# A change to a kernel

A Trainium2 kernel in raw Bass. Each change is traced through the code before it is run; then its result is given, and at the end why.

## The inputs

From the reference program:

~~~python
D_MODEL = 1024
BATCH = 1
SEQ = 512
DEPTH = 2
DEC_BATCH = 8
DEC_SEQ = 4
PAST_LEN = 1024
PAGE_SIZE = 128
N_A_LAYERS = DEPTH // 2
N_B_LAYERS = DEPTH - N_A_LAYERS
CHUNK = 128
A_WIDTH = 3 * D_MODEL // 4
A_GROUPS = 4
A_GROUP_DIM = A_WIDTH // A_GROUPS
MEM_TOKENS = 256
MEM_HEADS = 4
MEM_HEAD_DIM = 64
MEM_WIDTH = MEM_HEADS * MEM_HEAD_DIM
HEAD_DIM = 64
NSA_HEADS = A_WIDTH // HEAD_DIM
NSA_KV_HEADS = 4
GQA_GROUP = NSA_HEADS // NSA_KV_HEADS
NSA_WIDTH = NSA_HEADS * HEAD_DIM
KV_WIDTH = NSA_KV_HEADS * HEAD_DIM
N_BRANCH = 3
CMP_BLOCK = 32
CMP_STRIDE = 16
CMP_RATIO = CMP_BLOCK // CMP_STRIDE
CMP_HIDDEN = 2 * HEAD_DIM
SEL_BLOCK = 64
SEL_TOPK = 16
WINDOW = 512
SEL_Q_BLOCK = 32
ROPE_THETA = 500000.0
ROPE_DIM = HEAD_DIM // 4
D_FF = 4 * D_MODEL
DEEPNORM_ALPHA = (2.0 * DEPTH) ** 0.25
DEEPNORM_BETA = (8.0 * DEPTH) ** -0.25
LN_EPS = 1e-5
NEG = -1e30
FORCE_BONUS = 1e4
kernel_name = "yoco_gmlp_nsa_memory_decoder_step"
~~~

The reference program's inputs, by name, type and shape:

~~~text
x_prompt: float32 [1, 512, 1024]
x_sample: float32 [8, 4, 1024]
cache_cmp_kv: float32 [80, 128, 2, 4, 64]
cache_slc_kv: float32 [80, 128, 2, 4, 64]
cache_win_kv: float32 [8, 512, 2, 4, 64]
cache_mem_kv: float32 [2, 8, 256, 2, 4, 64]
page_table: int32 [8, 8]
mem_prompt: float32 [1, 256, 1024]
w_in_a: float32 [1, 1024, 1792]
ln_v_g: float32 [1, 768]
ln_v_b: float32 [1, 768]
w_spatial: float32 [1, 4, 128, 128]
b_spatial: float32 [1, 4, 128]
w_out_a: float32 [1, 1024, 1024]
w_in_b: float32 [1, 1024, 1060]
w_out_b: float32 [1, 1024, 1024]
w_kv_shared: float32 [1024, 1536]
cmp_pe: float32 [32, 2, 64]
w_phi1: float32 [32, 2, 64, 128]
w_phi2: float32 [2, 128, 64]
w_mem_kv: float32 [2, 1024, 512]
ln1_g: float32 [2, 1024]
ln1_b: float32 [2, 1024]
ln2_g: float32 [2, 1024]
ln2_b: float32 [2, 1024]
w_up: float32 [2, 1024, 4096]
w_down: float32 [2, 4096, 1024]
~~~

## The kernel

This version passes the check below. Parts that the changes do not touch are left out, as marked.

~~~python
from contextlib import ExitStack
import numpy as np
import concourse.bass as bass
from concourse import mybir
F32 = mybir.dt.float32
F32R = mybir.dt.float32r
I32 = mybir.dt.int32
ACT = mybir.ActivationFunctionType
ALU = mybir.AluOpType
AX = mybir.AxisListType.X
P = 128
D = 1024
# ... lines 13 to 21 left out
HD = 64
NH, NG, GQ = 12, 4, 3
FF = 4096
MEM = 256
PAST, PAGE = 1024, 128
STRIDE = 16
NSTR = PAST // STRIDE
# ... lines 29 to 33 left out
SCALE = HD ** -0.5
NEG = -1e30
QROWS = NG * GQ * DEC
C_ID, C_ONE, C_CAUS, C_CMP, C_VAL = 0, 128, 256, 768, 896
# ... lines 38 to 40 left out
SLOT = 2048
# ... lines 42 to 107 left out
def build(nc, w, o, scratch):
    with ExitStack() as ctx:
# ... lines 110 to 118 left out
        def sem(name):
            return ctx.enter_context(nc.semaphore(name))
        ps = ctx.enter_context(nc.psum_tensor("ps", [P, 8, 512], F32))
# ... lines 122 to 140 left out
        lnp = sb("lnp", [P, 76])
        kc_s = sb("kc_s", [P, NB, 2, NSTR])
        vc_s = sb("vc_s", [NSTR, NB, NG * HD])
        pe_bias = sb("pe_bias", [P, 2])
# ... lines 145 to 159 left out
        xc_hi = sb("xc_hi", [P, 2 * 8 * 512], F32R, at=addr["arena"])
        xc_lo = sb("xc_lo", [P, 2 * 8 * 512], F32R, at=addr["arena"] + 4 * 8192)
        phi_hi = sb("phi_hi", [P, 2 * SLOT], F32R, at=addr["resid"])
        phi_lo = sb("phi_lo", [P, 2 * SLOT], F32R, at=addr["sum1"])
        phi_raw = sb("phi_raw", [P, 2 * SLOT], F32, at=addr["w_raw"])
        small_rows = sb("small_rows", [P, 2 * NB * QROWS], F32, at=addr["q_bd"])
# ... lines 166 to 171 left out
        ident = cst[:, C_ID:C_ID + P]
        ones = cst[:, C_ONE:C_ONE + P]
        def region(t, at, *shape, parts=P):
            n = int(np.prod(shape))
            v = t[0:parts, at:at + n]
            names = "abcd"[:len(shape)]
            if len(shape) == 1:
                return v
            return v.rearrange(f"p ({' '.join(names)}) -> p {' '.join(names)}",
                               **{x: s for x, s in zip(names[:-1], shape[:-1])})
        stage_end = sem("stage_end")
        consts_in = sem("consts_in")
# ... lines 184 to 197 left out
        def meet(eng, stage):
            eng.drain().then_inc(stage_end, 1)
            eng.wait_ge(stage_end, 4 * (stage + 1))
# ... lines 201 to 229 left out
        def split_lo(dve, s1, par, n):
            dve.wait_ge(hi_ready, s1)
            nc.vector.tensor_tensor(w_lo[:, par, 0:n], w_raw[:, par, 0:n], w_hi[:, par, 0:n].bitcast(F32),
                                    ALU.subtract).then_inc(split_ready, 1)
        def act_split(act, s):
            if s < N_SLOTS:
                split_hi(act, s % 2, loaded(s), tiles_through(s - 2) if s >= 2 else None, slot_n(s))
# ... lines 237 to 309 left out
        def act_square(act, src, par, ready, ready_at, ln, step, cols=slice(0, TOK)):
# ... lines 311 to 313 left out
        def pool_sums(pool, src, par, ready, ready_at, ln, step, cols=slice(0, TOK)):
# ... lines 315 to 325 left out
        def pe_ln_first(pe):
            for b, v, done in ((4, sum1, sum1_done), (6, sum2, sum2_done)):
                pe.wait_ge(done, sums_at(0) + KA)
# ... lines 329 to 331 left out
        def pe_ln_half(pe, j, half):
            steps = LN_STEPS[j + 1] - (0 if half else TAIL[j])
            for b, v, done in ((4, sum1, sum1_done), (6, sum2, sum2_done)):
                pe.wait_ge(done, sums_at(j + 1) + steps)
# ... lines 336 to 342 left out
        def act_std(act, n, cols):
            act.wait_ge(var_ready, n)
            nc.scalar.activation(tmp[:, 0, cols], tmp[:, 0, cols], ACT.Sqrt, bias=cst[:, C_EPS:C_EPS + 1]).then_inc(std_ready, 1)
        def dve_var(dve, n, used, n_feat, cols, banks):
# ... lines 347 to 350 left out
            nc.vector.scalar_tensor_tensor(out=tmp[:, 0, cols].rearrange("p (h t) -> p h t", t=HALF), in0=ps[:, banks, 0:HALF],
                                           scalar=1.0 / n_feat, in1=tmp[:, 1, cols].rearrange("p (h t) -> p h t", t=HALF),
                                           op0=ALU.mult, op1=ALU.subtract).then_inc(var_ready, 1)
# ... lines 354 to 430 left out
        def act_norm(act, j, half, m):
            cols = cols_of(half)
            act.wait_ge(scaled, KA + half_no(j, half) + m + 1)
            nc.scalar.activation(x_tile(x_hi, m)[:, cols] if j < 3 else resid[:, m, cols], resid[:, m, cols], ACT.Identity,
                                 bias=lnp[:, 16 * j + 8 + m:16 * j + 9 + m]).then_inc(ln_hi, 1)
        def act_tail(act, j):
# ... lines 437 to 443 left out
            if nxt is not None:
                act_split(act, nxt)
# ... lines 446 to 450 left out
            if nxt is not None:
                act_split(act, nxt + 1)
# ... lines 453 to 459 left out
            if j < 3:
                for m in range(KD):
                    act.wait_ge(ln_lo, half_no(j, 1) + m + 1)
                    r = resid[:, m, cols_of(1)]
                    nc.scalar.activation(r, r, ACT.Identity, bias=lnp[:, 16 * j + 8 + m:16 * j + 9 + m]).then_inc(ln_whole, 1)
        def pool_tail(pool, j):
# ... lines 466 to 468 left out
            for half in range(2):
                pool.wait_ge(mean_ready, stat_no(j, half))
                for m in range(KD):
                    r = resid[:, m, cols_of(half)]
                    nc.gpsimd.tensor_tensor(r, r, mean[:, cols_of(half)], ALU.subtract).then_inc(centred, 1)
# ... lines 474 to 476 left out
            if j < 3:
                for m in range(KD):
                    pool.wait_ge(ln_lo, half_no(j, 0) + m + 1)
                    r = resid[:, m, cols_of(0)]
                    nc.gpsimd.tensor_scalar(r, r, lnp[:, 16 * j + 8 + m:16 * j + 9 + m], None, ALU.add).then_inc(ln_whole, 1)
        def dve_norm(dve, j, half, between=None):
            cols = cols_of(half)
            for m in range(KD + 2):
                if m == 4 and between is not None:
                    between()
                if m < KD:
                    r = resid[:, m, cols]
                    dve.wait_ge(centred, KA + half_no(j, half) + m + 1)
                    nc.vector.scalar_tensor_tensor(out=r, in0=r, scalar=lnp[:, 16 * j + m:16 * j + m + 1],
                                                   in1=rstd[:, cols], op0=ALU.mult, op1=ALU.mult).then_inc(scaled, 1)
                if m >= 2 and j < 3:
                    n = m - 2
                    dve.wait_ge(ln_hi, half_no(j, half) + n + 1)
                    nc.vector.scalar_tensor_tensor(out=x_tile(x_lo, n)[:, cols], in0=resid[:, n, cols],
                                                   scalar=lnp[:, 16 * j + 8 + n:16 * j + 9 + n],
                                                   in1=x_tile(x_hi, n)[:, cols].bitcast(F32), op0=ALU.add,
                                                   op1=ALU.subtract).then_inc(ln_lo, 1)
# ... lines 499 to 521 left out
        def each(eng, count, body, last_apart, first_apart=False):
            if first_apart:
                body(0, True, False)
            with eng.Fori(int(first_apart), count - 1 if last_apart else count) as i:
# ... lines 526 to 616 left out
        def dve_mlp(dve, l):
            for h in range(2):
                s0, t0, q0 = MLP_W[l] + 16 * h, MLP_T[l] + 24 * h, 32 * l + 16 * h
                def up(i, first, last):
                    for e in range(2):
                        if not (first and e == 0):
                            split_lo(dve, s0 + e + 2 + 2 * i, (s0 + e + 1) % 2, SLOT)
                        for n in range(2):
# ... lines 625 to 628 left out
                            nc.vector.tensor_tensor(h_lo[:, j, :], sq[:, n:n + 1, :], h_hi[:, j, :].bitcast(F32),
                                                    ALU.subtract).then_inc(h_lo_ready, 1)
# ... lines 631 to 692 left out
        small_in = sem("small_in")
        pages_in = sem("pages_in")
        phi1_in = sem("phi1_in")
        phi1_b_in = sem("phi1_b_in")
        cmp_in = [sem("cmp_in_even"), sem("cmp_in_odd")]
        rows_ready = sem("rows_ready")
        turned = sem("turned")
        turned_act = sem("turned_act")
        turned_dve = sem("turned_dve")
        params_turned = sem("params_turned")
        params_read = sem("params_read")
        hidden = sem("hidden")
        gelued = sem("gelued")
        blocks = sem("blocks")
        blocks_read = sem("blocks_read")
        phi_hi_ready = sem("phi_hi_ready")
# ... lines 709 to 714 stand in the diff
        def phi_tiles(t):
            return t[:, :].rearrange("p (l c n) -> p l c n", c=2, n=P)
        def xc_group(t, c, s):
            at = 4096 * c + 512 * s
            return t[:, at:at + 512]
        def load_phi1(eng, dst, done):
            for e in range(2):
# ... lines 722 to 733 stand in the diff
                    src = w["cmp_pe"].rearrange("(l e) c d -> e c l d", e=2)[e, c]
                    sp.dma_start(pe_rows[16 * c:16 * c + 16, HD * e:HD * e + HD], src).then_inc(small_in, 16)
            row = 0
            for l in range(2):
                for name in ("ln1_g", "ln1_b", "ln2_g", "ln2_b"):
                    sp.dma_start(ln_rows[row:row + 8, :], w[name][l].rearrange("(k p) -> k p", p=P)).then_inc(small_in, 16)
                    row += 8
            for name in ("ln_v_g", "ln_v_b"):
                sp.dma_start(ln_rows[row:row + KA, :], w[name][0].rearrange("(k p) -> k p", p=P)).then_inc(small_in, 16)
# ... lines 743 to 751 stand in the diff
                sp.dma_start(pages_s[:, b:b + 1], bass.AP(pt.tensor, pt.offset + 8 * b, [[1, 8], [0, 16], [1, 1]])
                             ).then_inc(pages_in, 16)
        N_SMALL = 16 * (8 + 2 + 4 + 2)
        PHI1_ONCE = 16 * 4
        cmp_rows_dram = w["cache_cmp_kv"].rearrange("n (a s) c h d -> (n a) (s c h d)", s=STRIDE)
        def pool_stage0(pool):
            pool.wait_ge(rows_ready, 1)
# ... lines 759 to 768 stand in the diff
                                             bass.IndirectOffsetOnAxis(rows_c[:, q:q + 1], 0)).then_inc(cmp_in[q % 2], 16)
        def turn_read(n):
            if n < 64:
                return turned_dve, n + 1
            return (turned_dve, 64 + (n - 64) // 2 + 1) if n % 2 == 0 else (turned_act, 64 + (n - 64) // 2 + 1)
        def pe_turn_group(pe, raw, n, n_str, first_wait):
            c, s = n // 8 % 2, n % 8
            at = raw[0:n_str, 0:STRIDE * ROW].rearrange("p (s e x) -> p s e x", s=8, e=2)
            if n - 4 >= first_wait:
# ... lines 778 to 784 stand in the diff
            c, s = n // 8 % 2, n % 8
# ... lines 786 to 794 stand in the diff
                    act.wait_ge(hidden, n // 8 - 1)
                act.wait_ge(turned, n + 1)
                for src, hi, _ in turn_views(n):
                    ins = nc.scalar.activation(hi, src, ACT.Copy)
                ins.then_inc(turned_act, 1)
        def dve_turn_lo(dve, n0, n1):
            for n in range(n0, n1):
                if n % 8 == 0 and n >= 16:
                    dve.wait_ge(hidden, n // 8 - 1)
                dve.wait_ge(turned_act, n + 1)
                for src, hi, lo in turn_views(n):
                    ins = nc.vector.tensor_tensor(lo, src, hi.bitcast(F32), ALU.subtract)
                ins.then_inc(turned_dve, 1)
        def pe_hidden_split(pe, q, c, between):
            if q:
                pe.wait_ge(gelued, 2 * (q - 1) + c + 1)
# ... lines 811 to 820 stand in the diff
                between(s)
        def act_gelu_split(act, q, c):
            act.wait_ge(hidden, 2 * q + c + 1)
# ... lines 824 to 832 stand in the diff
                for s in range(8):
                    n = 64 + 8 * c + s
                    if n % 2 != (who == "act"):
                        continue
                    eng.wait_ge(turned, n + 1)
                    for e in range(2):
                        for hp in range(2):
                            src = ps[HD * hp:HD * hp + HD, 2 + n % 4, 64 * e:64 * (e + 1)].rearrange("p (g n) -> p g n", g=2)
                            to = dst[HD * e:HD * e + HD, c, s, :].rearrange("p (g h n) -> p g h n", g=2, h=2)[:, :, hp, :]
                            ins = nc.scalar.activation(to, src, ACT.Copy) if who == "act" else nc.vector.tensor_copy(to, src)
                    ins.then_inc(turned_act if who == "act" else turned_dve, 1)
        def pe_compress_hidden(pe, q, src, wts, n0, n_seq, n_str):
            for c in range(2):
# ... lines 846 to 848 left out
                cols = NG * n_seq * n_str
                out = ps[:, 6 + c, 0:cols]
                out1 = out.rearrange("p (a n) -> p a n", n=n_str)[:, :, 0:n_str - 1]
# ... lines 852 to 854 left out
                for s in range(8):
                    nxt = src[:, c, s, :].rearrange("p (a n) -> p a n", n=n_str)[:, :, 1:n_str]
# ... lines 857 to 859 left out
        def act_compress_gelu(act, q, dst, cols, cs=(0, 1)):
            for c in cs:
# ... lines 862 to 864 left out
                nc.scalar.activation(dst[:, c, 0:cols], ps[:, 6 + c, 0:cols], ACT.Gelu_apprx_tanh,
                                     bias=pe_bias[:, c:c + 1]).then_inc(gelued, 1)
        def pe_compress_out(pe, q, src, n_seq, n_str):
            pe.wait_ge(gelued, 2 * q + 2)
            if q:
                pe.wait_ge(blocks_read, q)
            per = n_seq * n_str
            for h in range(NG):
                e, pr = h % 2, h // 2
                nc.tensor.matmul(ps[HD * e:HD * e + HD, 0, pr * per:(pr + 1) * per], phi2[:, 0, :],
                                 src[:, 0, h * per:(h + 1) * per], start=True, stop=True)
            for b in range(n_seq):
                for h in range(NG):
                    at = h * per + b * n_str
                    mm = nc.tensor.matmul(ps[0:n_str, 1, (b * NG + h) * HD:(b * NG + h + 1) * HD],
# ... lines 880 to 958 stand in the diff
                                            ALU.mult, ALU.add).then_inc(rows_ready, 1)
                    dve_split(dve, 0)
                    dve_split(dve, 1)
                if q:
                    dve.wait_ge(blocks, q)
                    b = 2 * (q - 1)
                    nc.vector.tensor_copy(kc_s[:, b:b + 2, :, :].rearrange("p b g n -> p g b n"),
# ... lines 966 to 971 stand in the diff
        x_read = sem("x_read")
        x_hi_ready = sem("x_hi_ready")
        mem_hi_ready = sem("mem_hi_ready")
        operands_ready = sem("operands_ready")
        x_rows = region(xalt, 0, 5, D)
        m_rows = region(xalt, 5 * D, 2, D)
        m_hi, m_lo = h_lo[:, 0:4, :].rearrange("p a t -> p (a t)"), h_lo[:, 4:8, :].rearrange("p a t -> p (a t)")
        m_hi, m_lo = [x[:, 0:2048].rearrange("p (k m) -> p k m", m=MEM) for x in (m_hi, m_lo)]
        mkv = region(arena, 13184, 2, 2, 512)
        def pool_stage1(pool):
            pool.wait_ge(turned, 48)
# ... lines 983 to 987 left out
        def pe_stage1(pe):
            pe.wait_ge(rows_in, 48)
            for n in range(14):
                if n >= 4:
                    pe.wait_ge(x_read, n - 3)
                for k in range(4):
# ... lines 994 to 1000 left out
                    mm = nc.tensor.transpose(ps[:, 4 + n % 4, k * m:(k + 1) * m], src, ident[0:m, 0:m])
# ... lines 1002 to 1007 left out
        def act_stage1(act):
# ... lines 1009 to 1013 left out
            for s in range(W_MEM, W_MEM + 4):
                if s:
                    act_split(act, s + 1)
# ... lines 1017 to 1028 left out
        def dve_stage1(dve):
            for n in range(14):
# ... lines 1031 to 1037 left out
                else:
                    dve.wait_ge(mem_hi_ready, n - 9)
                    cols = slice((n - 10) // 2 * P, ((n - 10) // 2 + 1) * P)
                    ins = nc.vector.tensor_tensor(m_lo[:, k:k + 4, cols], bank.rearrange("p (k m) -> p k m", k=4),
                                                  m_hi[:, k:k + 4, cols].bitcast(F32), ALU.subtract)
# ... lines 1043 to 1046 left out
            for s in range(W_MEM, W_MEM + 5):
                if s >= 2:
                    dve_split(dve, s)
                if s in (W_MEM + 2, W_MEM + 3):
                    k = s - W_MEM - 2
                    dve.wait_ge(x_hi_ready, k + 1)
                    nc.vector.tensor_tensor(x3(x_lo)[:, 4 * k:4 * k + 4, :], resid[:, 4 * k:4 * k + 4, :],
                                            x3(x_hi)[:, 4 * k:4 * k + 4, :].bitcast(F32), ALU.subtract)
# ... lines 1055 to 1058 left out
        ATT_SIGNALS = ("scored", "max_ready", "exp_done", "weight", "normed", "turned", "pt_act", "pt_dve", "summed", "hi", "lo")
# ... lines 1060 to 1064 left out
        def att_totals(att):
            n, events = len(att["items"]), events_before(att, len(att["items"]))
            owners = [event_reader(att, ev)[0] for ev in range(events)]
            return {**{k: n for k in ("scored", "max_ready", "exp_done", "weight", "normed")}, "turned": events,
                    "pt_act": owners.count("act"), "pt_dve": owners.count("dve"), "summed": len(att["jobs"]),
                    "hi": len(att["outs"]), "lo": len(att["outs"])}
# ... lines 1071 to 1077 left out
        def wait_copied(eng, att, sm, ev):
            who, v = event_reader(att, ev)
            eng.wait_ge(*after(sm, "pt_act" if who == "act" else "pt_dve", v))
        def pt_place(att, job, parts=P):
# ... lines 1082 to 1084 left out
        def pe_att(pe, att, sm):
            items, jobs = att["items"], att["jobs"]
            done = 0
            for n in range(len(items) + SUM_LAG):
# ... lines 1089 to 1110 left out
                if 0 <= v < len(items):
                    u, ev = items[v], events_before(att, v)
                    pe.wait_ge(*after(sm, "normed", v + 1))
                    if u["block"]:
                        for i in range(NQT):
                            if ev + i >= 2:
                                wait_copied(pe, att, sm, ev + i - 2)
                            for r in range(GQ):
                                at = 32 * (GQ * i + r)
                                mm = nc.tensor.transpose(ps[0:32, 6 + (ev + i) % 2, r * P:(r + 1) * P],
                                                         att["pc"][:, at:at + 32], ident)
                            mm.then_inc(sm["turned"], 1)
                    else:
                        if ev >= 2:
                            wait_copied(pe, att, sm, ev - 2)
                        for c in range(0, u["n"], P):
                            mm = nc.tensor.transpose(ps[:, 6 + ev % 2, c:c + P], att["p"][:, v % 5, c:c + P], ident)
                        mm.then_inc(sm["turned"], 1)
                while done < len(jobs) and jobs[done]["due"] == n - SUM_LAG:
                    j = jobs[done]
                    out = ps[HD * j["e"]:HD * j["e"] + HD, j["out"] % 2, 0:P * j["tiles"]]
                    if j["first"] and j["out"] >= 2:
                        pe.wait_ge(*after(sm, "lo", j["out"] - 1))
# ... lines 1134 to 1136 left out
                    else:
                        for t in range(j["tiles"]):
                            wait_copied(pe, att, sm, events_before(att, j["due"] - t))
                        pt = pt_place(att, done)
# ... lines 1141 to 1145 left out
                    done += 1
        def att_copy(eng, who, att, sm, v):
            u, ev = att["items"][v], events_before(att, v)
            for i in range(NQT if u["block"] else 1):
                if event_reader(att, ev + i)[0] != who:
                    continue
                eng.wait_ge(*after(sm, "turned", ev + i + 1))
                bank = ps[:, 6 + (ev + i) % 2, :]
                if u["block"]:
                    if u["free_at"]:
                        eng.wait_ge(*after(sm, "summed", u["free_at"] + 3 * i))
                    dst, src = att["ptc"][:, i, :], bank[0:32, 0:GQ * P]
                else:
                    if u["free_at"]:
                        eng.wait_ge(*after(sm, "summed", u["free_at"]))
# ... lines 1161 to 1166 left out
        def act_att(act, att, sm, before):
            items, outs, done = att["items"], att["outs"], 0
            for n in range(len(items) + SUM_LAG + 1):
# ... lines 1170 to 1173 left out
                if n < len(items):
# ... lines 1175 to 1178 left out
                    else:
                        if n >= 5:
                            act.wait_ge(*after(sm, "turned", events_before(att, n - 4)))
                        nc.scalar.activation(att["p"][:, n % 5, 0:u["n"]], ps[:, 2 + n % 4, 0:u["n"]], ACT.Exp,
                                             bias=stat[:, 4 + r:5 + r], scale=SCALE if u["mask"] is None else -1.0,
                                             accum_out=stat[:, 8 + r:9 + r]).then_inc(sm["exp_done"], 1)
                while done < len(outs) and outs[done]["due"] == n - SUM_LAG - 1:
                    x = outs[done]
                    act.wait_ge(*after(sm, "summed", x["jobs"]))
                    src = ps[HD * x["e"]:HD * x["e"] + HD, done % 2, 0:x["cols"]]
                    nc.scalar.activation(x["hi"], src.rearrange("p (a t) -> p a t", a=x["hi"].shape[1]),
                                         ACT.Copy).then_inc(sm["hi"], 1)
                    done += 1
        def dve_att(dve, att, sm, before):
# ... lines 1193 to 1195 left out
            items, outs, done = att["items"], att["outs"], 0
            for n in range(len(items) + SUM_LAG + 2):
# ... lines 1198 to 1217 left out
                if n < len(items):
# ... lines 1219 to 1222 left out
                    if u["block"]:
                        pc3 = att["pc"].rearrange("p (a n) -> p a n", n=32)
                        if u["turned"]:
                            dve.wait_ge(*after(sm, "turned", u["turned"]))
# ... lines 1227 to 1233 left out
                        nc.vector.tensor_tensor(pc3, pc3, strided(att["pc_st"][:, 0:1], (1, 12), (0, 32)),
                                                ALU.subtract).then_inc(sm["max_ready"], 1)
                    elif u["mask"] is None:
# ... lines 1237 to 1247 left out
                while done < len(outs) and outs[done]["due"] == n - SUM_LAG - 2:
                    x = outs[done]
                    dve.wait_ge(*after(sm, "hi", done + 1))
                    src = ps[HD * x["e"]:HD * x["e"] + HD, done % 2, 0:x["cols"]]
                    nc.vector.tensor_tensor(x["lo"], src.rearrange("p (a t) -> p a t", a=x["hi"].shape[1]),
                                            x["hi"].bitcast(F32), ALU.subtract).then_inc(sm["lo"], 1)
                    done += 1
        def pool_att(pool, att, sm):
            for n, u in enumerate(att["items"]):
# ... lines 1257 to 1261 left out
                else:
                    pr = att["p"][:, n % 5, 0:u["n"]]
                    one = stat[:, 12 + n % 4:13 + n % 4]
                    if u["gate"] is None:
                        ins = nc.gpsimd.tensor_scalar(pr, pr, one, None, ALU.mult)
                    else:
                        ins = nc.gpsimd.tensor_scalar(pr, pr, one, u["gate"], ALU.mult, ALU.mult)
                    ins.then_inc(sm["normed"], 1)
        def no_prep(eng, n):
# ... lines 1271 to 1273 left out
        def dve_samples(dve, k0, times):
            dve.wait_ge(samples_hi, times)
            nc.vector.tensor_tensor(x3(x_lo)[:, k0:KD, SEQ:TOK], o_s[:, k0:KD, :],
                                    x3(x_hi)[:, k0:KD, SEQ:TOK].bitcast(F32), ALU.subtract)
        def mem_sems(name):
            return {k: sem(f"{name}_{k}") for k in
                    ("k_in0", "k_in1", "v_in", "q_ready", "turned", "kt_ready", "scored", "max_ready", "exp_done", "normed",
                     "p_turned", "pt_ready", "summed", "merged")}
        def pool_mem_key(pool, l, M, sm, b):
            kv = w["cache_mem_kv"][l].rearrange("b (p s) c h d -> b p s (c h d)", s=2)
            if b >= 2:
                pool.wait_ge(sm["turned"], M["past"]["turned"] + b - 1)
# ... lines 1286 to 1296 left out
        def pe_mem(pe, M, sm):
# ... lines 1298 to 1305 left out
            for b in range(NB):
# ... lines 1307 to 1309 left out
                for tt in range(2):
                    for s in range(2):
                        mm = nc.tensor.transpose(ps[:, 4 + b % 2, (2 * tt + s) * P:(2 * tt + s + 1) * P],
                                                 M["k"][:, b % 2, s, tt * P:(tt + 1) * P], ident)
                mm.then_inc(sm["turned"], 1)
# ... lines 1315 to 1318 left out
            for s in range(2):
                mm = nc.tensor.transpose(ps[:, 6, s * P:(s + 1) * P], M["p"][:, s * P:(s + 1) * P], ident)
# ... lines 1321 to 1330 left out
            for x in range(2 * NB):
                mm = nc.tensor.transpose(ps[:, 7, 8 * x:8 * x + 8], M["sums"][:, x * P:(x + 1) * P], ident[0:8, 0:8])
            mm.then_inc(sm["p_turned"], 1)
        def act_mem(act, M, sm):
            for b in range(NB):
                act.wait_ge(sm["turned"], M["past"]["turned"] + b + 1)
# ... lines 1337 to 1428 left out
        def pool_stage2(pool):
# ... lines 1430 to 1445 left out
            for m in range(KA):
                nc.gpsimd.tensor_tensor(v_t[:, m, :], v_t[:, m, :], mean[:, :], ALU.subtract).then_inc(centred, 1)
# ... lines 1448 to 1457 left out
        def pe_stage2(pe):
# ... lines 1459 to 1502 left out
            pe.wait_ge(ua["lo"], 4)
            pe_mem(pe, MA, mem_a)
            meet(pe, 2)
        def act_stage2(act):
            for s in range(W_INA, W_INA + 7):
                act_split(act, s + 1)
                for n in range(2):
# ... lines 1510 to 1513 left out
                    nc.scalar.activation(halves(dst), pair(t), ACT.Gelu_apprx_tanh if x < 2 * KA else ACT.Copy).then_inc(read_act, 1)
# ... lines 1515 to 1518 left out
            for m in range(KA):
                act.wait_ge(scaled, m + 1)
                nc.scalar.activation(v_t[:, m, :], v_t[:, m, :], ACT.Identity,
                                     bias=lnp[:, 70 + m:71 + m]).then_inc(v_normed, 1)
# ... lines 1523 to 1773 left out
        def dve_stage3(dve):
# ... lines 1775 to 1787 left out
            for g in range(NG):
                e, pr = g % 2, g // 2
# ... lines 1790 to 1793 left out
        def pool_stage3(pool):
            nc.gpsimd.memset(q_bd[:, :, :, :], 0.0).then_inc(q_bd_clear, 1)
            names = ("cmp", "slc", "win")
            for c in range(6):
# ... lines 1798 to 1803 left out
                done = kv_out[c] if c < 2 else outputs
                pool.dma_start(o[names[br] + "_p"].rearrange("(j p) v x -> v p j x", p=P)[kv], src[:, 0:4, :]).then_inc(done, 16)
                if br < 2:
                    dst = o[names[br] + "_s"][:, kv, :]
                    pool.dma_start(dst, src[0:SAMP, NQT, :]).then_inc(done, 16)
# ... lines 1809 to 1832 left out
        for name, parts, dims in (("pc", QROWS, (NB, 64)), ("pct", 64, (NB, QROWS)), ("pgt", 64, (NB, QROWS)),
                                  ("imp", QROWS, (NB, 14)), ("eq", QROWS, (NB, 14)), ("bias", QROWS, (NB, 16)), ("bx", QROWS, (P,)),
                                  ("snew", QROWS, (2, NB, DEC)), ("mx", QROWS, (NB, 2, 3)), ("st", QROWS, (4, NB))):
# ... lines 1836 to 1839 left out
        c_turned, c_copied, c_gated, c_imp, c_imp_read, c_imp2, c_done = (
            sem(f"c_{x}") for x in ("turned", "copied", "gated", "imp", "imp_read", "imp2", "done"))
        slc_in = [sem("slc_in_0"), sem("slc_in_1"), sem("slc_in_2")]
        s_turned, s_read_a, s_read_d, s_scored, s_max, s_exp, s_normed, s_summed, s_moved, s_sum_turned, s_out = (
            sem(f"s_{x}") for x in ("turned", "read_act", "read_dve", "scored", "max", "exp", "normed",
# ... lines 1845 to 1862 left out
        def nsa_att(items, jobs, outs):
            tile_jobs = len(jobs)
            for g in range(NG):
                e, pr = g % 2, g // 2
# ... lines 1867 to 1906 left out
        def q_part(g):
            e, pr = g % 2, g // 2
            return q_t[HD * e:HD * e + HD, GQ * pr:GQ * pr + GQ, 0:SEQ]
        def k_part(g):
            e, pr = g % 2, g // 2
# ... lines 1912 to 1931 left out
        def dve_prep(dve, n):
# ... lines 1933 to 1949 left out
            nc.vector.tensor_tensor(ks[g % 2][own(g), :, 1, :], k_part(g), ks[g % 2][own(g), :, 0, :].bitcast(F32),
                                    ALU.subtract).then_inc(k_lo_ready, 1)
            dve.wait_ge(q_hi_ready, g + 1)
            nc.vector.tensor_tensor(qs[g % 2][other(g), :, :], q_part(g), qs[g % 2][own(g), :, :].bitcast(F32),
                                    ALU.subtract).then_inc(q_lo_ready, 1)
# ... lines 1955 to 1959 left out
        def pool_stage4(pool):
# ... lines 1961 to 1969 left out
            pool.wait_ge(turned, 80)
# ... lines 1971 to 1983 left out
        def pe_stage4(pe):
# ... lines 1985 to 1988 left out
            pe.wait_ge(phi1_b_in, PHI1_ONCE)
# ... lines 1990 to 2027 left out
            def turn_keys(b):
# ... lines 2029 to 2031 left out
                for x in range(6):
                    n = s_group(b, x)
                    bank_wait(n)
                    for s in range(4):
                        src = slc[b % 3][:, 4 * (x % 2) + s, :] if x < 4 else win[b % 3][:, s, :]
                        pr = x // 2 if x < 4 else x - 4
# ... lines 2038 to 2109 left out
        def s_copy(eng, who, b, xs):
            for x in xs:
# ... lines 2112 to 2116 left out
                eng.wait_ge(s_turned, n + 1)
# ... lines 2118 to 2130 left out
        def act_stage4(act):
# ... lines 2132 to 2143 left out
            for b in range(NB):
# ... lines 2145 to 2147 left out
                nc.scalar.activation(small["snew"][:, 1, b, :], small["snew"][:, 1, b, :], ACT.Exp,
                                     bias=nm[:, 1:2], scale=SCALE, accum_out=sm[:, 3:4]).then_inc(s_exp, 1)
# ... lines 2150 to 2154 left out
                nc.scalar.activation(small["snew"][:, 0, b, :], small["snew"][:, 0, b, :], ACT.Exp,
                                     bias=nm[:, 0:1], scale=SCALE, accum_out=sm[:, 2:3]).then_inc(s_exp, 1)
# ... lines 2157 to 2170 left out
        def dve_stage4(dve):
# ... lines 2172 to 2186 left out
            nc.vector.tensor_tensor(live, sc, bcast(st[:, 0, :], NCS), ALU.subtract).then_inc(c_centred, 1)
# ... lines 2188 to 2217 left out
            nc.vector.tensor_scalar(small["bias"][:, :, 1:15], eq, NEG, None, ALU.mult).then_inc(c_done, 1)
# ... lines 2219 to 2258 left out
            for g in range(NG):
                e, pr = g % 2, g // 2
# ... lines 2261 to 2402 left out
~~~

## The check

Each version is built for the chip and then run in the instruction-level simulator with its race detector on. The run must end, and the outputs must be finite and agree with the reference within bounds. A version can fail by a data race, a semaphore race, a deadlock, NaN or inf, wrong values, a read of memory that it has not written, or a refusal by the build. The simulator fills memory that was never written with NaN and refuses most reads of bytes that still belong to an earlier tile. The race detector takes semaphore waits and drains, with what follows from them, as order. Queue order serves between TensorE's matmuls and transposes, except in the row-tile case below; on another engine it does not order a compute instruction's write after an earlier compute instruction's read, whatever the distance. It also counts as data races, when nothing orders them, two engines on one PSUM bank and 32-partition quadrant, reads included; two matmuls from different row tiles of one tiling mode into one bank and quadrant; and two Pool instructions in which different Q7 cores both read or both write the same 16 partitions, the cores being counted from each operand's start partition. A wait on an engine's compute instruction covers its earlier compute instructions. Most reads of SBUF or PSUM bytes last written under another tensor's name are refused, padding included.

## Change 1, to the kernel above

~~~diff
--- before.py
+++ after.py
@@ -709,6 +709,8 @@
         phi_ready = [sem("phi_ready_keys"), sem("phi_ready_values")]
         cmp_raw = [xalt, walt]
         gel = region(arena, 16384, 2, 512)
+        pe_row = region(small_rows, 3 * P, P, parts=1)
+        phi1_values_in = sem("phi1_values_in")
         pe_rows = region(small_rows, 0, P, parts=32)
         ln_rows = region(small_rows, P, P, parts=76)
         pe_cols = region(small_rows, 2 * P, 32)
@@ -722,12 +724,17 @@
                 src = w["w_phi1"].rearrange("(l e) c d n -> e d l c n", e=2)[e]
                 for c in range(2):
                     eng.dma_start(dst[HD * e:HD * e + HD, :, c, :], src[:, :, c, :]).then_inc(done, 16)
+        def load_phi(eng, c, done):
+            for e in range(2):
+                src = w["w_phi1"].rearrange("(l e) c d n -> e d l c n", e=2)[e]
+                eng.dma_start(phi_tiles(phi_raw)[HD * e:HD * e + HD, :, c, :], src[:, :, c, :]).then_inc(done, 16)
         def sp_stage0(sp):
             pt = w["page_table"]
             for q in range(4):
                 sp.dma_start(pages_c[:, q:q + 1], bass.AP(pt.tensor, pt.offset + 16 * q, [[1, 16], [0, 8], [1, 1]])
                              ).then_inc(pages_in, 16)
             sp.dma_start(cst[:, C_K8:NCONST], w["consts"][:, C_K8:NCONST]).then_inc(pages_in, 16)
+            sp.wait_ge(rows_ready, 1)
             sp.dma_start(cst[:, 0:C_K8], w["consts"][:, 0:C_K8]).then_inc(consts_in, 16)
             for c in range(2):
                 for e in range(2):
@@ -743,9 +750,11 @@
                 row += KA
             for c in range(2):
                 sp.dma_start(phi2[:, c, :], w["w_phi2"][c]).then_inc(small_in, 16)
+            sp.wait_ge(cmp_in[0], 16)
+            load_phi(sp, 1, phi1_values_in)
             for c in range(2):
                 sp.wait_ge(phi_ready[c], 1)
-            sp.wait_ge(params_turned, 2)
+            sp.wait_ge(params_turned, 4)
         def sp_pages(sp):
             pt = w["page_table"]
             for b in range(NB):
@@ -759,10 +768,6 @@
             for q in range(4):
                 if q == 1:
                     pool.wait_ge(cmp_in[0], 16)
-                if q == 2:
-                    pool.wait_ge(phi_hi_ready, 2)
-                    lo, raw, hi = (phi_tiles(t)[:, :, 1, :] for t in (phi_lo, phi_raw, phi_hi))
-                    nc.gpsimd.tensor_tensor(lo, raw, hi.bitcast(F32), ALU.subtract).then_inc(phi_ready[1], 1)
                 if q >= 2:
                     pool.wait_ge(turned, 16 * (q - 1))
                 nc.gpsimd.indirect_dma_start(cmp_raw[q % 2][:, 0:STRIDE * ROW], None, cmp_rows_dram,
@@ -778,7 +783,10 @@
                 pe.wait_ge(*turn_read(n - 4))
             for e in range(2):
                 for pr in range(2):
-                    mm = nc.tensor.transpose(ps[:, 2 + n % 4, (2 * e + pr) * n_str:(2 * e + pr + 1) * n_str],
+                    out = ps[:, 2 + n % 4, (2 * e + pr) * n_str:(2 * e + pr + 1) * n_str]
+                    if n < 64:
+                        out = out.rearrange("p (n b) -> p b n", b=2)
+                    mm = nc.tensor.transpose(out,
                                              at[:, s, e, (2 * c + pr) * P:(2 * c + pr + 1) * P], ident[0:n_str, 0:n_str])
             mm.then_inc(turned, 1)
         def turn_views(n):
@@ -786,9 +794,9 @@
             for e in range(2):
                 for hp in range(2):
                     src = ps[HD * hp:HD * hp + HD, 2 + n % 4, 2 * P * e:2 * P * (e + 1)]
-                    hi, lo = (xc_group(t, c, s)[HD * e:HD * e + HD, :].rearrange("p (n g h b) -> p h g b n", g=2, h=2, b=2)[:, hp]
+                    hi, lo = (xc_group(t, c, s)[HD * e:HD * e + HD, :].rearrange("p (g h x) -> p g h x", g=2, h=2)[:, :, hp, :]
                               for t in (xc_hi, xc_lo))
-                    yield src.rearrange("p (g b n) -> p g b n", g=2, b=2), hi, lo
+                    yield src.rearrange("p (g x) -> p g x", g=2), hi, lo
         def act_turn_hi(act, n0, n1):
             for n in range(n0, n1):
                 if n % 8 == 0 and n >= 16:
@@ -811,10 +819,12 @@
             for s in range(8):
                 pe.wait_ge(turned_dve, 16 * q + 8 * c + s + 1)
                 for j in range(2):
-                    hi, lo = xc_group(xc_hi, c, s)[:, 8 * j:512], xc_group(xc_lo, c, s)[:, 8 * j:512]
+                    out, hi, lo = (x.rearrange("p (h y) -> p h y", h=NG) for x in
+                                   (ps[:, 6 + c, :], xc_group(xc_hi, c, s), xc_group(xc_lo, c, s)))
+                    out, hi, lo = out[:, :, 0:P - 2 * j], hi[:, :, 2 * j:P], lo[:, :, 2 * j:P]
                     w1, w2 = (phi_tiles(t)[:, 8 * j + s, c, :] for t in (phi_hi, phi_lo))
                     for x, (lhsT, rhs) in enumerate(split_terms(w1, w2, hi, lo)):
-                        mm = nc.tensor.matmul(ps[:, 6 + c, 0:512 - 8 * j], lhsT, rhs, start=j == 0 and s == 0 and x == 0,
+                        mm = nc.tensor.matmul(out, lhsT, rhs, start=j == 0 and s == 0 and x == 0,
                                               stop=j == 1 and s == 7 and x == 2, skip_group_check=True)
                 if s == 7:
                     mm.then_inc(hidden, 1)
@@ -824,9 +834,9 @@
             if q:
                 act.wait_ge(blocks, q)
             else:
-                act.wait_ge(params_read, 2)
-            nc.scalar.activation(gel[:, c, :].rearrange("p (a n) -> p a n", n=NSTR),
-                                 ps[:, 6 + c, :].rearrange("p (n a) -> p a n", n=NSTR), ACT.Gelu_apprx_tanh,
+                act.wait_ge(params_read, 3 + 2 * c)
+            nc.scalar.activation(gel[:, c, :].rearrange("p (h b n) -> p h b n", h=NG, b=2),
+                                 ps[:, 6 + c, :].rearrange("p (h n b) -> p h b n", h=NG, b=2), ACT.Gelu_apprx_tanh,
                                  bias=pe_bias[:, c:c + 1]).then_inc(gelued, 1)
         def compress_copy(eng, who, dst):
             for c in range(2):
@@ -880,79 +890,91 @@
                                           src[:, 1, at:at + n_str], phi2[:, 1, :], start=True, stop=True)
             mm.then_inc(blocks, 1)
         def pe_stage0(pe):
-            def params():
-                pe.wait_ge(small_in, N_SMALL)
-                nc.tensor.transpose(ps[:, 7, 0:76], ln_rows[:, :], ident[0:76, 0:76])
-                nc.tensor.transpose(ps[:, 7, 128:160], pe_rows[:, :], ident[0:32, 0:32]).then_inc(params_turned, 1)
-                pe.wait_ge(params_read, 1)
-                pe.wait_ge(phi1_in, PHI1_ONCE)
-                for c in range(2):
-                    for l in range(16):
-                        mm = nc.tensor.matmul(ps[:, 7, 256 + c:257 + c], phi_tiles(phi_raw)[:, l, c, :],
-                                              pe_cols[:, 16 * c + l:16 * c + l + 1], start=l == 0, stop=l == 15)
+            def bias(c):
+                for l in range(16):
+                    mm = nc.tensor.matmul(ps[0:1, 1, 0:P], pe_cols[:, 16 * c + l:16 * c + l + 1], phi_tiles(phi_raw)[:, l, c, :],
+                                          start=l == 0, stop=l == 15)
                 mm.then_inc(params_turned, 1)
-            pe.wait_ge(consts_in, 16)
+            def bias_column(c):
+                pe.wait_ge(params_read, 2 + 2 * c)
+                nc.tensor.transpose(ps[:, 1, 256:257], pe_row, ident[0:1, 0:1]).then_inc(params_turned, 1)
             def turn(n):
                 if n < 64:
                     q = n // 16
                     if n % 16 == 0:
                         pe.wait_ge(cmp_in[q % 2], 16 * (q // 2 + 1))
                     pe_turn_group(pe, cmp_raw[q % 2], n, P, 0)
-            for n in range(8):
+            pe.wait_ge(consts_in, 16)
+            pe.wait_ge(small_in, N_SMALL)
+            nc.tensor.transpose(ps[:, 1, 0:76], ln_rows[:, :], ident[0:76, 0:76])
+            nc.tensor.transpose(ps[:, 1, 128:160], pe_rows[:, :], ident[0:32, 0:32]).then_inc(params_turned, 1)
+            for n in range(4):
                 turn(n)
-            params()
             for q in range(4):
                 for c in range(2):
+                    def between(s):
+                        if q == 0 and s == 3:
+                            pe.wait_ge(params_read, 1 + 2 * c)
+                            bias(c)
+                        if q == 0 and s == 5:
+                            bias_column(c)
+                        if c == 0 and q >= 1 and s == 2:
+                            pe_compress_out(pe, q - 1, gel, 2, NSTR)
+                        turn(16 * q + 8 * c + s + 4)
                     if q == 0:
                         pe.wait_ge(phi_ready[c], 1)
-                        pe.wait_ge(params_read, 2)
-                    pe_hidden_split(pe, q, c, lambda s: turn(16 * q + 8 * c + 8 + s))
-                    if c == 1 and q < 3:
-                        pe_compress_out(pe, q, gel, 2, NSTR)
+                    pe_hidden_split(pe, q, c, between)
             pe_compress_out(pe, 3, gel, 2, NSTR)
             meet(pe, 0)
         def act_stage0(act):
-            load_phi1(act, phi_tiles(phi_raw), phi1_in)
             def phi(c):
-                act.wait_ge(phi1_in, PHI1_ONCE)
+                act.wait_ge(phi1_values_in if c else phi1_in, 32)
                 nc.scalar.activation(phi_tiles(phi_hi)[:, :, c, :], phi_tiles(phi_raw)[:, :, c, :], ACT.Copy).then_inc(phi_hi_ready, 1)
-            act_turn_hi(act, 0, 4)
+            act.wait_ge(rows_ready, 1)
+            load_phi(act, 0, phi1_in)
+            act_turn_hi(act, 0, 1)
             phi(0)
-            act_turn_hi(act, 4, 8)
+            act_turn_hi(act, 1, 6)
             phi(1)
-            act_turn_hi(act, 8, 16)
+            act_turn_hi(act, 6, 12)
             for q in range(4):
-                for c in range(2):
-                    if q == 3 and c == 0:
-                        act.wait_ge(turned, 64)
-                        act_split(act, 0)
-                        act_split(act, 1)
-                    act_gelu_split(act, q, c)
-                    if q < 3:
-                        act_turn_hi(act, 16 * (q + 1) + 8 * c, 16 * (q + 1) + 8 * c + 8)
+                act_gelu_split(act, q, 0)
+                act_turn_hi(act, 16 * q + 12, min(16 * q + 20, 64))
+                if q == 3:
+                    act.wait_ge(turned, 64)
+                    act_split(act, 0)
+                    act_split(act, 1)
+                act_gelu_split(act, q, 1)
+                act_turn_hi(act, 16 * q + 20, min(16 * q + 28, 64))
             meet(act, 0)
         def dve_stage0(dve):
-            def params():
-                dve.wait_ge(small_in, N_SMALL)
-                dve.wait_ge(params_turned, 1)
-                nc.vector.tensor_copy(lnp[:, :], ps[:, 7, 0:76])
-                nc.vector.tensor_copy(pe_cols[:, :], ps[:, 7, 128:160]).then_inc(params_read, 1)
-                dve.wait_ge(phi_hi_ready, 1)
-                lo, raw, hi = (phi_tiles(t)[:, :, 0, :] for t in (phi_lo, phi_raw, phi_hi))
-                nc.vector.tensor_tensor(lo, raw, hi.bitcast(F32), ALU.subtract).then_inc(phi_ready[0], 1)
-                dve.wait_ge(params_turned, 2)
-                nc.vector.tensor_copy(pe_bias[:, :], ps[:, 7, 256:258]).then_inc(params_read, 1)
+            def phi(c):
+                dve.wait_ge(phi_hi_ready, c + 1)
+                lo, raw, hi = (phi_tiles(t)[:, :, c, :] for t in (phi_lo, phi_raw, phi_hi))
+                nc.vector.tensor_tensor(lo, raw, hi.bitcast(F32), ALU.subtract).then_inc(phi_ready[c], 1)
+            def bias(c):
+                dve.wait_ge(params_turned, 2 + 2 * c)
+                nc.vector.tensor_copy(pe_row[:, :], ps[0:1, 1, 0:P]).then_inc(params_read, 1)
+                dve.wait_ge(params_turned, 3 + 2 * c)
+                nc.vector.tensor_copy(pe_bias[:, c:c + 1], ps[:, 1, 256:257]).then_inc(params_read, 1)
             dve.wait_ge(pages_in, 16 * 5)
             nc.vector.tensor_scalar(rows_c[:, :], pages_c[:, :], float(PAGE // STRIDE), cst[:, C_K8:C_K8 + 1],
                                     ALU.mult, ALU.add).then_inc(rows_ready, 1)
             dve.wait_ge(consts_in, 16)
-            for q in range(5):
-                if q == 0:
-                    dve_turn_lo(dve, 0, 8)
-                    params()
-                    dve_turn_lo(dve, 8, 16)
-                elif q < 4:
-                    dve_turn_lo(dve, 16 * q, 16 * q + 16)
+            dve.wait_ge(small_in, N_SMALL)
+            dve.wait_ge(params_turned, 1)
+            nc.vector.tensor_copy(lnp[:, :], ps[:, 1, 0:76])
+            nc.vector.tensor_copy(pe_cols[:, :], ps[:, 1, 128:160]).then_inc(params_read, 1)
+            dve_turn_lo(dve, 0, 1)
+            phi(0)
+            dve_turn_lo(dve, 1, 6)
+            phi(1)
+            dve_turn_lo(dve, 6, 8)
+            bias(0)
+            dve_turn_lo(dve, 8, 15)
+            bias(1)
+            dve_turn_lo(dve, 15, 24)
+            for q in range(1, 5):
                 if q == 4:
                     dve.wait_ge(pages_in, 16 * (5 + NB))
                     nc.vector.tensor_scalar(rows_s[:, :], pages_s[:, :], float(PAGE // 8), cst[:, C_K16:C_K16 + 1],
@@ -966,6 +988,8 @@
                                           ps[:, 0, 0:256].rearrange("p (g b n) -> p g b n", g=2, b=2))
                     nc.vector.tensor_copy(vc_s[:, b:b + 2, :],
                                           ps[0:NSTR, 1, :].rearrange("p (b x) -> p b x", b=2)).then_inc(blocks_read, 1)
+                if q < 4:
+                    dve_turn_lo(dve, 16 * q + 8, min(16 * q + 24, 64))
             meet(dve, 0)
         rows_in = sem("rows_in")
         x_turned = sem("x_turned")
~~~

### Trace

1. Hunks in order.
 - New names: `pe_row` (partition 0, columns 384 to 511 of `small_rows`) and `phi1_values_in`.
 - `load_phi` loads one half of `phi_raw` with two DMAs. SP waits `rows_ready` before the large constants load.
 - SP loads half 1 after `cmp_in[0]` reaches 16, and now waits `params_turned` 4.
 - Pool loses its `phi_lo` subtraction for half 1.
 - The turn transposes (banks 2 to 5) write columns as (n b). `turn_views` stores `xc` as (g h x).
 - The hidden matmuls (banks 6, 7) shift by 2 inside each head. Gelu reads (h n b) and waits `params_read` 3 or 5.
 - PE, ACT and DVE stage 0 are reordered. Parameters move from bank 7 to bank 1, and the bias is a row that is turned into a column.
 - DVE turns after the block copies.

2. Space and first writers. NB is 8 and QROWS is 48, so `small_rows` has 2*8*48 = 768 columns. `pe_row` ends at 512, and `pe_cols` ends at 288. DVE writes `pe_row` under the `small_rows` name before PE reads it. No overlap, and no unwritten byte.

3. SP counts. The small loads are 4 + 8 + 2 + 2 = 16, and `N_SMALL` is 256, so the reorder leaves the count intact. `rows_ready` needs only `pages_in` 80, which comes from five DMAs issued before SP's new wait. SP then waits `cmp_in[0]`, which needs Pool's first gather, which needs `rows_ready`: no cycle.
 Could the q=2 gather meet SP's wait of 16? Pool waits `cmp_in[0]` 16 at q=1 before it can issue q=2, so the first gather alone always meets it. That closes the semaphore question.

4. Removed Pool subtraction. `phi_ready[1]` now comes from DVE `phi(1)`, after `phi_hi_ready` 2. ACT `phi(1)` waits `phi1_values_in` 32, which is two DMAs of 16. `phi_ready[c]` is incremented once each. Do later weights overwrite `phi_raw` too soon? SP waits both `phi_ready` and `params_turned` 4. The increments are: 1 parameters, 2 bias(0), 3 column(0), 4 bias(1), 5 column(1). Value 4 is the last matmul that reads `phi_raw`; column(1) reads only `pe_row`. Ordered.

5. Layout. A raw row index is 64*b + n. The output view `"p (n b) -> p b n"` puts it at column 2n + b, within 128 columns of a bank. The view is [128, 2, 64] with an element step of 2, in fp32; the Trainium skill says that a strided output sets only the columns it addresses, and the half-word hazard concerns only 1- and 2-byte transposes. Whether the builder's transpose takes a three-dimensional output is not printed; the total of 128 agrees.
 `turn_views` gives src [64, 2, 128] and hi [64, 2, 128], stored at head 2g + h. In the hidden matmul, j=0 covers [4, 128] and j=1 takes output 0:126 from input 2:128, which is n+1 at the same b. n=63 lacks the second half, as in the old 512 − 8 form. Only the first matmul has `start`, over all 512 columns. Gelu maps (h n b) to (h b n), which is the old (a n) with a = (h b). The `rearrange` of `gel` agrees. Values are consistent.

6. Bias values. `pe_cols[:, 16c+l].T @ phi_raw[:, l, c, :]` gives [1, 128] summed over 16 l. The transpose of a [1, 128] operand with `ident[0:1, 0:1]` gives [128, 1]. Both operands start at partition 0. Is `phi_raw` half c loaded for PE? `pe.wait_ge(phi_ready[c], 1)` stands before `pe_hidden_split`, and its chain includes the DMA waits.

7. Bank 1 exclusivity. The parameter transposes give `params_turned` 1; DVE copies and gives `params_read` 1.
 - bias(0) waits 1. DVE copies the row: 2. The column waits 2. DVE copies the column: 3.
 - bias(1) waits 3; row: 4; column waits 4; copy: 5.
 - `pe_compress_out(0)` waits `gelued` 2, and ACT gelu(0,1) waits `params_read` 5, so DVE's last read precedes it.
 - Later outputs wait `blocks_read`.
 Rewriting `pe_row` for c=1 waits `params_turned` 4, after column(0). Row tiles in the bank: all these operands start at partition 0, so no two matmuls sit at different row positions. No conflict remains.

8. Deadlock, first trips. PE turns 0 to 3. ACT does hi 0, `phi(0)`, hi 1 to 5 (n=4 and 5 need PE at (0,0) s=0 and 1), then `phi(1)`. DVE does 0, `phi(0)`, 1 to 5, `phi(1)`, 6, 7. PE s=0 needs `turned_dve` 1 and `phi_ready[0]`, both before any later turn. At s=3 it needs 4, runs bias(0), then turns 7. DVE's n=7 needs that turn only, then waits `params_turned` 2, already coming. PE s=5 needs 6, s=7 needs 8: DVE has given 8 before bias(0).
 For c=1: s=3 needs `turned_dve` 12. DVE gives up to 15 before bias(1); s=5 needs 14 and s=6 needs 15. s=7 needs 16, after bias(1), whose column was issued at s=5. ACT turns to 11 before gelu(0,0); turn 11 is issued at (0,0) s=7. No cycle.

9. Middle trip. DVE turns 15 to 23 before its q=1 copy. Turn 23 is issued at (1,0) s=3, after `pe_compress_out(0)` at s=2, which needs `gelued` 2 and no `blocks_read`. ACT gelu(0,1) follows its turns 12 to 19, all issued by (0,1) s=7. At (2,0) s=2 `pe_compress_out(1)` needs `blocks_read` 1; DVE copies before turning 24 to 39, and only 39 lies behind that output. ACT gelu(1,1) follows turns 28 to 35, all issued by then. Progress holds.

10. Last trip. DVE ranges end at 24, 40, 56, 64; ACT ranges end at 12, 20, 28, ..., 60, 64, and the final range (68, 64) is empty. The call at q=3, c=1, s=7 is n = 67, refused by `n < 64`. ACT waits `turned` 64, reached at (3,1) s=3, then splits, then gelu(3,1). DVE's q=4 splits follow ACT's splits and precede only `blocks` 4: no cycle. `loaded(s)` is left out, but its loads come after SP's waits, which all complete by (0,1) s=3.

11. Reuse hazards. Group n≥16 overwrites `xc` half c; both ACT and DVE wait `hidden` n//8 − 1 at n%8 = 0, the group two back. For n=16 that is 1, group (0,0). PE reuses a turn bank after `turned_dve` n − 3, and DVE waited ACT for it. `gel` is rewritten after `blocks` q, given by `pe_compress_out(q-1)`, issued at s=2 ahead of hidden(q,0). ACT reads bank 6+c; PE rewrites it after `gelued` 2(q−1)+c+1. `pe_bias` column 1 is written while ACT may read column 0: different bytes.

12. Weighing. Every count and wait traced agrees. The riskiest new access is bank 1, shared by bias and block outputs; `act.wait_ge(params_read, 3 + 2 * c)` followed by the `gelued` wait closes it. The residual doubts are the builder's view of the split transpose output and left-out lines. The forecast is a pass.

Verdict before the run: it passes the check (chance of passing: 80 in 100).

### Result

The version passed the check.

## Why change 1 passed

A near version deadlocked:

~~~text
DeadlockException: Deadlock detected!
simulate(): machine quiescent with 58 timeline(s) still parked — deadlock:
  core 0 I-11952: parked on SemWait { wait: SyncWait { sync_type: semaphore, id: 137, ant_name: Some("turned"), wait_mode: sem_ge_imm, wait_value: Some(39), wait_reg: None }, receive_overhead_ns: 8 }
  core 0 I-136: parked on SemWait { wait: SyncWait { sync_type: semaphore, id: 105, ant_name: Some("split_ready"), wait_mode: sem_ge_imm, wait_value: Some(1), wait_reg: None }, receive_overhead_ns: 0 }
[cut]
~~~

From that version to this one:

~~~diff
--- before.py
+++ after.py
@@ -976,6 +976,4 @@
             dve_turn_lo(dve, 15, 24)
             for q in range(1, 5):
-                if q < 4:
-                    dve_turn_lo(dve, 16 * q + 8, min(16 * q + 24, 64))
                 if q == 4:
                     dve.wait_ge(pages_in, 16 * (5 + NB))
@@ -991,4 +989,6 @@
                     nc.vector.tensor_copy(vc_s[:, b:b + 2, :],
                                           ps[0:NSTR, 1, :].rearrange("p (b x) -> p b x", b=2)).then_inc(blocks_read, 1)
+                if q < 4:
+                    dve_turn_lo(dve, 16 * q + 8, min(16 * q + 24, 64))
             meet(dve, 0)
         rows_in = sem("rows_in")
~~~

The place that broke in the near version is DVE's order between the block copy and the low-half turns.

PE calls `pe_compress_out(pe, q - 1, gel, 2, NSTR)` at `s == 2` of c = 0, ahead of `turn(16 * q + 8 * c + s + 4)`. At q = 2, turns up to 37 are out, and `pe_compress_out` for 1 waits `blocks_read` 1. Turn 38 follows it on the same queue.

In this version DVE's trip q = 1 waits `blocks` 1, copies, increments `blocks_read`, and only then runs `dve_turn_lo(dve, 16 * q + 8, min(16 * q + 24, 64))`, turns 24 to 39. The copy needs none of those turns, so PE proceeds.

The near version ran turns 24 to 39 before that copy. DVE's turn 38 waits `turned_act` 39, ACT's turn 38 waits `turned` 39, PE waits `blocks_read` 1, and DVE's copy stands behind turn 38: a cycle. The message's `turned` wait of 39 matches ACT's link. The PE and DVE links come from the code, since the printed part of the message does not show them. The parked `split_ready` wait of 1 is likely a consequence: `dve_split` stands in trip q = 4.

The deciding rule comes from the code: each engine's stream is in order, so a wait blocks what follows it.

On a chip. No chip run of this version is shown, and a pass in the simulator leaves that open.

The trace in hindsight. The forecast was right, and step 9 decided it: it states that DVE copies before turning 24 to 39.

Step 9 is false in "only 39 lies behind that output": at q = 2, c = 0, turn 38 is issued at s = 2 after `pe_compress_out`, and turn 39 at s = 3, so two turns lie behind it. The conclusion stands.

The result settles step 5's doubt whether the builder takes the split transpose output. Step 10 left `loaded(s)` to omitted lines; the run ended, so it did not block in the simulator. Step 12 named bank 1 as the riskiest access, while the near version broke on DVE's order.

To carry over. When a reorder lets one engine turn groups ahead, check for each consumer signal that the engine issues it before waiting on a group that the producer issues only after waiting on that signal; count the groups issued up to that wait.
